# A change to a kernel

A Trainium2 kernel in Tile. Each change is traced through the code before it is run; then its result is given, and at the end why.

## The inputs

From the reference program:

~~~python
D_MODEL = 1024
BATCH = 1
SEQ = 1024
DEPTH = 1
DEC_BATCH = 8
DEC_SEQ = 8
PAST_LEN = 8192
PAGE_SIZE = 128
MIX_WIDTH = D_MODEL
A_GROUPS = 4
A_WIDTH = MIX_WIDTH // 2
A_CH = A_WIDTH // A_GROUPS
CHUNK = 128
R_HEADS = 4
R_WIDTH = MIX_WIDTH - A_WIDTH
R_DK = R_WIDTH // R_HEADS
R_DV = R_WIDTH // R_HEADS
RET_CHUNK = 128
ROPE_BASE = 10000.0
IN_WIDTH = 2 * A_WIDTH + 4 * R_WIDTH
N_MEM = 256
CA_HEADS = 4
CA_DH = D_MODEL // CA_HEADS
PEER_HEADS = 8
PEER_KEYS = 128
PEER_EXPERTS = PEER_KEYS * PEER_KEYS
PEER_TOPK = 16
PEER_DKEY = 256
PEER_DHALF = PEER_DKEY // 2
PEER_BLOCK = 128
ALPHA = (2 * DEPTH) ** 0.25
BETA = (8 * DEPTH) ** -0.25
LN_EPS = 1e-5
kernel_name = 'hybrid_gmlp_retention_peer_step'
_first_inputs = setup_inputs
_narrow_inputs = setup_inputs
~~~

The reference program's inputs, by name, type and shape:

~~~text
x_prompt: float32 [1, 1024, 1024]
x_sample: float32 [8, 8, 1024]
mem_prompt: float32 [1, 256, 1024]
cache_mem_k: float32 [1, 8, 256, 4, 256]
cache_mem_v: float32 [1, 8, 256, 4, 256]
state_ret: float32 [1, 8, 4, 128, 128]
w_in: float32 [1, 1024, 3072]
w_s: float32 [1, 4, 128, 128]
b_s: float32 [1, 4, 128]
gate_ln_g: float32 [1, 4, 128]
gate_ln_b: float32 [1, 4, 128]
ret_gn_g: float32 [1, 4, 128]
ret_gn_b: float32 [1, 4, 128]
w_o: float32 [1, 1024, 1024]
ln1_g: float32 [1, 1024]
ln1_b: float32 [1, 1024]
ca_wq: float32 [1, 1024, 1024]
ca_wk: float32 [1, 1024, 1024]
ca_wv: float32 [1, 1024, 1024]
ca_wo: float32 [1, 1024, 1024]
ln2_g: float32 [1, 1024]
ln2_b: float32 [1, 1024]
peer_wq: float32 [1, 1024, 2048]
peer_subkeys: float32 [1, 8, 2, 128, 128]
peer_u: float32 [1, 16384, 1024]
peer_v: float32 [1, 16384, 1024]
ln3_g: float32 [1, 1024]
ln3_b: float32 [1, 1024]
~~~

## The kernel

This version passes the check below. Parts that the changes do not touch are left out, as marked.

~~~python
from contextlib import ExitStack
import numpy as np
import concourse.bass as bass
import concourse.tile as tile
from concourse import mybir
from concourse._compat import with_exitstack
F32 = mybir.dt.float32
I32 = mybir.dt.int32
U32 = mybir.dt.uint32
AF = mybir.ActivationFunctionType
ALU = mybir.AluOpType
AX = mybir.AxisListType
D = 1024
NT = 8
SMP = 8
KB = 8
QK = 2
ALPHA = 2.0 ** 0.25
EPS = 1e-5
GAM = [1.0 - 2.0 ** (-5.0 - h) for h in range(4)]
BATCHES = [[0], [1, 2], [3, 4], [5, 6], [7, 8]]
NWB = 6
NG = 6
LAG = 4
NFL = 4
NEG = -3.0e38
def rows(t):
    return 64 if t == SMP else 128
C_OFF = {}
def _consts():
    f = np.float32
    i = np.arange(128, dtype=np.float64)
    cols = []
    off = [0]
    def put(name, a):
        a = np.asarray(a, np.float64).astype(f)
        full = np.zeros((128, int(np.prod(a.shape[1:]))), f)
        full[: a.shape[0]] = a.reshape(a.shape[0], -1)
        C_OFF[name] = (off[0], full.shape[1])
        off[0] += full.shape[1]
        cols.append(full)
    put("ident", np.eye(128))
    inv = (f(1.0) / (f(10000.0) ** (np.arange(64, dtype=f) / f(64)))).astype(f)
    pos = np.zeros((9, 128), f)
    for t in range(8):
        pos[t] = np.arange(128) + 128 * t
    pos[8] = 8192 + np.arange(128) % 8
    ang = (pos[:, :, None] * inv[None, None, :]).astype(f)
    global ROT
    ROT = np.ascontiguousarray(np.stack([np.cos(ang), np.sin(ang)], 2).reshape(9, 128, 128).astype(f))
    g = np.array(GAM)
    s = i[:64] % 8
    bb = i[:64] // 8
    put("qd", np.stack([g[None] ** (i[:, None] + 1), np.pad(g[None] ** (s[:, None] + 1), ((0, 64), (0, 0)))], 1))
    put("kd", np.stack([g[None] ** (127 - i[:, None]), np.pad(g[None] ** (7 - s[:, None]), ((0, 64), (0, 0)))], 1))
    m = (i[None, :] >= i[:, None])[:, None, :] * g[None, :, None] ** (-(i[:, None, None] + 1))
    put("mask", m)
    ms = ((s[None, :] >= s[:, None]) & (bb[None, :] == bb[:, None]))[:, None, :] * g[None, :, None] ** (-(s[:, None, None] + 1))
    put("mask_s", ms)
    put("tri", (i[None, :] >= i[:, None]) * 1.0)
    put("tri_s", ((s[None, :] >= s[:, None]) & (bb[None, :] == bb[:, None])) * 1.0)
    put("bm", (bb[:, None] == np.arange(8)[None]) * 1.0)
    put("i16", np.tile(np.arange(16.0)[None], (128, 1)))
    return np.concatenate(cols, 1)
CONST = _consts()
class Weights:
    def __init__(self, nc, pool, seq, src):
        self.nc, self.pool, self.seq, self.src = nc, pool, seq, src
        self.tiles = {}
        self.loaded = 0
        self.done = 0
        self.load()
    def load(self):
        while self.loaded < len(self.seq) and self.loaded < self.done + NWB:
            name, c, q = self.seq[self.loaded]
            w = self.pool.tile([128, QK, 512], F32, name="w", tag="w", bufs=NWB)
            self.nc.sync.dma_start(w, self.src[name][c, q])
            self.tiles[self.loaded] = w
            self.loaded += 1
    def mm(self, i, p, lT, last):
        for k in range(KB):
            u = (KB // QK) * i + k // QK
            self.nc.tensor.matmul(p, lhsT=lT(k), rhs=self.tiles[u][:, k % QK, :], start=k == 0, stop=k == KB - 1)
            if last and k % QK == QK - 1:
                del self.tiles[u]
                self.done += 1
                self.load()
@with_exitstack
def body(ctx: ExitStack, tc: tile.TileContext, a):
    nc = tc.nc
    sb = ctx.enter_context(tc.tile_pool(name="sb", bufs=1))
    ps = ctx.enter_context(tc.tile_pool(name="ps", bufs=1, space=bass.MemoryType.PSUM))
    dr = ctx.enter_context(tc.tile_pool(name="dr", bufs=1, space=bass.MemoryType.DRAM))
    ctx.enter_context(tc.manual_schedule())
    def T(shape, tag, bufs=1, dt=F32):
        return sb.tile(shape, dt, name=tag, tag=tag, bufs=bufs)
    def MM():
        return ps.tile([128, 512], F32, name="mm", tag="mm", bufs=3)
    def SM():
        return ps.tile([128, 512], F32, name="sm", tag="sm", bufs=3)
    def bc(ap1d, n, P=128):
        return bass.AP(tensor=ap1d.tensor, offset=ap1d.offset, ap=[[0, P], [1, n]])
    cst = T([128, CONST.shape[1]], "cst")
    nc.scalar.dma_start(cst, a["const"])
    def C(name, P=128):
        o, n = C_OFF[name]
        return cst[:P, o:o + n]
    ident = C("ident")
    i16 = C("i16")
    qdv = C("qd").rearrange("p (t h) -> p t h", t=2)
    kdv = C("kd").rearrange("p (t h) -> p t h", t=2)
    maskv = C("mask").rearrange("p (h i) -> p h i", h=4)
    maskv_s = C("mask_s").rearrange("p (h i) -> p h i", h=4)
    seq = []
    plan = []
    for bi, batch in enumerate(BATCHES):
        for name, n in (("w_in", 6), ("wk", 2), ("wv", 2), ("w_o", 2), ("wq", 2), ("wo", 2), ("pq", 4)):
            if name in ("wk", "wv") and bi:
# ... lines 119 to 129 left out
    S = T([128, 4, 128], "S")
    gl = T([128, 4, 512], "gl")
    diag = None
    mhalf = T([128, 1], "mhalf")
    nc.vector.memset(mhalf, -0.5)
    def load_small():
        nc.scalar.dma_start(wsT, a["wsT"])
        nc.scalar.dma_start(wsS, a["wsS"])
        nc.scalar.dma_start(bsT, a["bsT"])
        nc.scalar.dma_start(bsS, a["bsS"])
        for j, n in enumerate(("gate_ln_g", "gate_ln_b", "ret_gn_g", "ret_gn_b")):
            nc.scalar.dma_start(gl[:, j, :], bc(a[n], 512))
        nc.vector.tensor_tensor(wsT, wsT, C("tri").unsqueeze(1).to_broadcast([128, 4, 128]), op=ALU.mult)
        nc.vector.tensor_tensor(wsS, wsS, C("tri_s", 64).unsqueeze(1).to_broadcast([64, 4, 64]), op=ALU.mult)
        nc.vector.memset(S, 0.0)
    done = {}
    st = {}
    def stats(src, P, n, tag):
        b = T([128, 2, 6], "bn_" + tag, 2)
        w = min(n, 512)
        for j in range(n // w):
            nc.vector.bn_stats(b[:P, j, :], src[:, j * w:(j + 1) * w])
        mv = T([128, 4], "mv_" + tag, 3)
        nc.vector.bn_aggr(mv[:P, 0:2], b[:P, :n // w, :].rearrange("p a b -> p (a b)"))
        nc.vector.tensor_scalar(mv[:P, 2:3], mv[:P, 1:2], EPS, None, op0=ALU.add)
        nc.gpsimd.tensor_tensor(mv[:P, 2:3], mv[:P, 2:3], mhalf[:P], op=ALU.pow)
        nc.vector.scalar_tensor_tensor(mv[:P, 3:4], mv[:P, 0:1], -1.0, mv[:P, 2:3], op0=ALU.mult, op1=ALU.mult)
        return mv
    def norm(out, src, mv, P):
        nc.scalar.activation(out, src, AF.Identity, bias=mv[:P, 3:4], scale=mv[:P, 2:3])
    def transposes(src, P, n):
        p = SM()
        for j in range(n):
            nc.tensor.transpose(p[:, j * P:(j + 1) * P], src[:P, j * 128:(j + 1) * 128], ident[:P, :P])
        return p
    def post_gate(t, c, p):
        P = rows(t)
# ... lines 167 to 189 left out
    def post_ret(t, h, p):
        P = rows(t)
# ... lines 192 to 211 left out
        nc.scalar.activation(kd, k, AF.Copy, scale=kdv[:P, kind, h:h + 1])
        yield
        tp = SM()
        nc.tensor.transpose(tp[:, 0:P], q, ident[:P, :P])
        nc.tensor.transpose(tp[:, 128:128 + P], k, ident[:P, :P])
        qk = T([128, 2, 128], "g2", 3)
        nc.scalar.activation(qk[:, :, :P], tp[:, :256].rearrange("p (a b) -> p a b", a=2)[:, :, :P], AF.Copy)
        if smp:
            S8 = T([128, 8, 128], "ckv", 3)
            nc.sync.dma_start(S8, a["state"].rearrange("(b h) p e -> h p b e", h=4)[h])
            nc.vector.tensor_copy(st["dg"][:, h % 2, :].rearrange("p (b x) -> p b x", x=72)[:, :, 0:8],
                                  tp[:, :64].rearrange("p (b x) -> p b x", x=8))
            vm = T([128, 8, 128], "ckv", 3)
            nc.vector.tensor_tensor(vm[:64], v.unsqueeze(1).to_broadcast([64, 8, 128]),
                                    C("bm", 64).unsqueeze(2).to_broadcast([64, 8, 128]), op=ALU.mult)
        yield
        ip = SM()
        nc.tensor.matmul(ip[:P, :P], lhsT=qk[:, 1, :P], rhs=qk[:, 0, :P], start=True, stop=True)
        im = T([128, 128], "im", 2)
        nc.vector.tensor_mul(im[:P, :P], ip[:P, :P], (maskv_s if smp else maskv)[:P, h, :])
        yield
        op = SM()
        nc.tensor.matmul(op[:P, :128], lhsT=im[:P, :P], rhs=v, start=True, stop=False)
        if smp:
            for b in range(8):
                nc.tensor.matmul(op[:P, :128], lhsT=st["dg"][:, h % 2, b * 64:b * 64 + 64], rhs=S8[:, b, :],
                                 start=False, stop=b == 7)
            sn = T([128, 8, 128], "ckv", 3)
            for j in range(2):
                kv = SM()
                nc.tensor.matmul(kv, lhsT=kd, rhs=vm[:64, 4 * j:4 * j + 4, :].rearrange("p a b -> p (a b)"),
                                 start=True, stop=True)
                nc.vector.scalar_tensor_tensor(sn[:, 4 * j:4 * j + 4, :].rearrange("p a b -> p (a b)"),
                                               S8[:, 4 * j:4 * j + 4, :].rearrange("p a b -> p (a b)"), GAM[h] ** 8, kv,
                                               op0=ALU.mult, op1=ALU.add)
            nc.scalar.dma_start(a["rs_out"].rearrange("(b h) p e -> h p b e", h=4)[h], sn)
# ... lines 248 to 255 left out
        mv = stats(op[:P, :128], P, 128, "r")
        on = T([128, 128], "on", 2)
# ... lines 258 to 263 left out
    def to_aT(src, t, key):
        P = rows(t)
        aT = T([128, 8, 128], "aT", 3)
        st[key, t] = aT
        for j in range(2):
            p = transposes(src[:, j * 512:(j + 1) * 512], P, 4)
            dst = aT[:, 4 * j:4 * j + 4, :P]
            nc.scalar.activation(dst, p[:, :4 * P].rearrange("p (a b) -> p a b", a=4), AF.Copy)
    def post_cat(t):
        to_aT(st.pop(("cat", t)), t, "catT")
        yield
    def xslice(t):
        return a["xs"] if t == SMP else a["xp"][t * 128:(t + 1) * 128, :]
    def post_res(t, c, p, key, res, which):
        P = rows(t)
# ... lines 279 to 293 left out
        mv = stats(pre[:P], P, 1024, "l")
# ... lines 295 to 298 left out
        if key == "x2":
            x2 = dr.tile([P, 1024], F32, name=f"x2d{t}")
            nc.sync.dma_start(x2, pre[:P])
            done["x2", t] = x2
        else:
            st[key, t] = pre
        yield
        to_aT(pre[:P], t, key + "T")
        yield
    def load_ln(which):
        g = T([128, 2, 1024], "lng", 1)
        for j, n in enumerate("gb"):
            nc.sync.dma_start(g[:, j, :], bc(a[f"ln{which}_{n}"], 1024))
        st["ln", which] = g
    def softmax(sc, P):
# ... lines 314 to 325 left out
    def post_att(t, c, p):
        P = rows(t)
# ... lines 328 to 330 left out
        tp = transposes(qc[:P], P, 4)
# ... lines 332 to 340 left out
        tp = transposes(pr[:P], P, 4)
# ... lines 342 to 347 left out
        for d in range(4):
            for mb in range(2):
                nc.tensor.matmul(cp[:, d * 128:(d + 1) * 128],
                                 lhsT=memv[:, mb, c * 512 + d * 128:c * 512 + (d + 1) * 128],
                                 rhs=pT[:, (d // 2) * 2 + mb, :], start=mb == 0, stop=mb == 1)
        nc.scalar.activation(st["caT", t][:, 4 * c:4 * c + 4, :P], cp[:, :4 * P].rearrange("p (a b) -> p a b", a=4),
                             AF.Copy)
        yield
    def post_att_s(c, p):
        t = SMP
        dg = st["dg"]
        dgv = dg.rearrange("p d (b x) -> p d b x", x=72)[:, :, :, 0:8]
        qc = T([128, 512], "g1", 3)
        nc.scalar.activation(qc[:64], p[:64], AF.Copy, scale=1.0 / 16.0)
        if c == 0:
            st["caT", t] = T([128, 8, 128], "aT", 3)
        tp = transposes(qc[:64], 64, 4)
        qT = T([128, 4, 128], "g2", 3)
        nc.scalar.activation(qT[:, :, :64], tp[:, :256].rearrange("p (a b) -> p a b", a=4), AF.Copy)
        sc = SM()
        for h in range(2):
            nc.vector.tensor_copy(dgv, qT[:, 2 * h:2 * h + 2, :64].rearrange("p d (b x) -> p d b x", x=8))
            for b in range(8):
                kb = T([128, 2, 256], "ckv", 3)
                nc.sync.dma_start(kb, a["ckT"][b, 2 * c + h])
                for j in range(2):
                    nc.tensor.matmul(sc[:64, h * 256:(h + 1) * 256], lhsT=dg[:, j, b * 64:b * 64 + 64], rhs=kb[:, j, :],
                                     start=b == 0 and j == 0, stop=b == 7 and j == 1)
        pr = softmax(sc, 64)
        tp = transposes(pr[:64], 64, 4)
        pT = T([128, 4, 128], "g4", 2)
        nc.scalar.activation(pT[:, :, :64], tp[:, :256].rearrange("p (a b) -> p a b", a=4), AF.Copy)
        cp = SM()
        for h in range(2):
            nc.vector.tensor_copy(dgv, pT[:, 2 * h:2 * h + 2, :64].rearrange("p d (b x) -> p d b x", x=8))
            for b in range(8):
                vb = T([128, 2, 256], "ckv", 3)
                nc.sync.dma_start(vb, a["cv"][b].rearrange("(mb p) d -> p mb d", p=128)[:, :, c * 512 + h * 256:c * 512 + h * 256 + 256])
                for mb in range(2):
                    nc.tensor.matmul(cp[:64, h * 256:(h + 1) * 256], lhsT=dg[:, mb, b * 64:b * 64 + 64], rhs=vb[:, mb, :],
                                     start=b == 0 and mb == 0, stop=b == 7 and mb == 1)
        ca = T([128, 512], "g1", 3)
        nc.scalar.activation(ca[:64], cp[:64], AF.Copy)
        cp = transposes(ca[:64], 64, 4)
        nc.scalar.activation(st["caT", t][:, 4 * c:4 * c + 4, :64], cp[:, :256].rearrange("p (a b) -> p a b", a=4), AF.Copy)
        yield
    def post_peer(t, c, p, sub):
        P = rows(t)
        if c == 0:
            st["eid", t] = T([128, 128], "eid", 2)
            done["gw", t] = T([128, 128], "gw", NFL)
            done["ix", t] = T([128, 128], "ix", NFL, I32)
            done["ixT", t] = T([128, 128], "ixT", NFL, I32)
        q = T([128, 512], "g1", 3)
        nc.scalar.activation(q[:P], p[:P], AF.Copy)
        yield
        tp = transposes(q[:P], P, 4)
        qT = T([128, 4, 128], "g2", 3)
        nc.scalar.activation(qT[:, :, :P], tp[:, :4 * P].rearrange("p (a b) -> p a b", a=4), AF.Copy)
# ... lines 407 to 449 left out
        ij = T([128, 2, 2, 16], "ij", 2)
        siv = sif[:P].rearrange("p (h c) e -> p c h e", c=2)
        for w in range(2):
# ... lines 453 to 456 left out
            for j in range(2):
                nc.vector.tensor_tensor(oh[:P, j], oh[:P, j], siv[:, w, j, :].unsqueeze(1).to_broadcast([P, 16, 16]),
                                        op=ALU.mult)
            nc.vector.tensor_reduce(ij[:P, w], oh[:P], axis=AX.X, op=ALU.add)
        eid = st["eid", t]
        nc.vector.scalar_tensor_tensor(eid[:P, c * 32:(c + 1) * 32].rearrange("p (h e) -> p h e", h=2), ij[:P, 0], 128.0,
                                       ij[:P, 1], op0=ALU.mult, op1=ALU.add)
        nc.vector.tensor_copy(done["ix", t][:P, c * 32:(c + 1) * 32], eid[:P, c * 32:(c + 1) * 32])
        gw = done["gw", t]
        sm = T([128, 4], "smx", 2)
        nc.vector.tensor_scalar(sm[:P, 0:2], fv[:P, :, 0], -1.0, None, op0=ALU.mult)
        for j in range(2):
            nc.scalar.activation(gw[:P, c * 32 + j * 16:c * 32 + j * 16 + 16], fv[:P, j, :], AF.Exp, bias=sm[:P, j:j + 1],
                                 accum_out=sm[:P, 2 + j:3 + j])
        nc.vector.reciprocal(sm[:P, 2:4], sm[:P, 2:4])
        for j in range(2):
            nc.vector.tensor_scalar(gw[:P, c * 32 + j * 16:c * 32 + j * 16 + 16],
                                    gw[:P, c * 32 + j * 16:c * 32 + j * 16 + 16], sm[:P, 2 + j:3 + j], None, op0=ALU.mult)
        done["u", t, c] = True
        yield
        if c == 3:
            tp = SM()
            nc.tensor.transpose(tp[:, :P], eid[:P], ident[:P, :P])
            nc.vector.tensor_copy(done["ixT", t][:, :P], tp[:, :P])
            done["v", t] = True
        yield
    active = []
    def add(t, g):
        active.append((t, g))
        step_all()
    def step_all():
        for e in list(active):
            try:
                next(e[1])
            except StopIteration:
                active.remove(e)
    def drain(t):
        while any(e[0] == t for e in active):
            step_all()
    def post_mem(which, c, mb, p):
        mk = T([128, 512], "g1", 3)
        nc.scalar.activation(mk, p, AF.Copy)
        nc.scalar.dma_start(a["mk_out" if which == "wk" else "mv_out"][mb * 128:(mb + 1) * 128, c * 512:(c + 1) * 512], mk)
        if which == "wv":
            nc.vector.tensor_copy(memv[:, mb, c * 512:(c + 1) * 512], mk)
            yield
            return
        yield
        tp = transposes(mk, 128, 4)
        nc.vector.tensor_copy(memkT[:, 4 * c:4 * c + 4, mb * 128:(mb + 1) * 128], tp.rearrange("p (a b) -> p a b", a=4))
        yield
    W = Weights(nc, sb, seq, a)
    def front():
        memT = [T([128, 8, 128], "ckv", 3) for _ in range(2)]
        for i, (bi, name, c) in enumerate(plan):
            batch = BATCHES[bi]
            if name == "w_in" and c == 0:
                while fin[0] < batch[-1] + 1 - NFL:
                    yield None
                for t in batch:
                    P = rows(t)
                    aT = T([128, 8, 128], "aT", 3)
                    nc.sync.dma_start(aT[:, :, :P], a["xsT"] if t == SMP else a["xpT"][t])
                    st["xT", t] = aT
                    st["cat", t] = T([128, 1024], "nat", 4)
                    st["rot", t] = T([128, 128], "rot", 3)
                    nc.scalar.dma_start(st["rot", t], a["rot"][t])
                if bi == 0:
                    load_small()
                    for mb in range(2):
                        nc.sync.dma_start(memT[mb], a["memT"][mb])
                if SMP in batch:
                    st["dg"] = T([128, 2, 576], "dg")
                    nc.vector.memset(st["dg"], 0.0)
            if name == "pq":
                sub = T([128, 4, 128], "sub", 2)
                nc.sync.dma_start(sub, a["subT"][:, 4 * c:4 * c + 4, :])
            if name == "w_o" and c == 0:
                load_ln(1)
            if name == "wo" and c == 0:
                load_ln(2)
            if name in ("wk", "wv"):
                for mb in range(2):
                    p = MM()
                    W.mm(i, p, lambda k: memT[mb][:, k, :], mb == 1)
                    add("m", post_mem(name, c, mb, p))
                    yield 7.5
                continue
            if name == "wq" and c == 0:
                drain("m")
            for t in batch:
                P = rows(t)
# ... lines 549 to 569 left out
                yield 9.0
        while active:
            step_all()
            yield 3.0
    fin = [0]
    jobs = []
    for t in range(9):
        P = rows(t)
        for k in range(128):
            jobs.append(("u", t, k))
        for r in range(32):
            for c in range(P // 32):
                jobs.append(("v", t, c * 32 + r))
    lng3 = T([128, 2, 1024], "lng3")
    def gathers():
        for j, n in enumerate("gb"):
            nc.sync.dma_start(lng3[:, j, :], bc(a[f"ln3_{n}"], 1024))
        Z = T([128, 16, 64], "Z")
        nc.vector.memset(Z, 0.0)
        bufs = {}
        x2s = {}
        hd = {}
        comb = {}
        wT = {}
        def use(m):
            kind, t, i = jobs[m]
            P = rows(t)
            g = bufs.pop(m)
            if kind == "u":
                if i == 0:
                    hd[t] = T([128, 128], "hd", 1)
                nc.vector.tensor_tensor_reduce(out=g[:P], in0=g[:P], in1=x2s[t][:P], scale=1.0, scalar=0.0, op0=ALU.mult,
                                               op1=ALU.add, accum_out=hd[t][:P, i:i + 1])
                if i == 127:
                    nc.scalar.activation(hd[t][:P], hd[t][:P], AF.Gelu_apprx_tanh)
                    nc.vector.tensor_mul(hd[t][:P], hd[t][:P], done["gw", t][:P])
                    tp = SM()
                    nc.tensor.transpose(tp[:, :P], hd[t][:P], ident[:P, :P])
                    wT[t] = T([128, 128], "wT", 1)
                    nc.vector.tensor_copy(wT[t][:, :P], tp[:, :P])
            else:
                c, r = i // 32, i % 32
                if i == 0:
                    comb[t] = [ps.tile([128, 512], F32, name="cb", tag="cb", bufs=2) for _ in range(2)]
                z = (r % 4) * 4
                if c == 0:
                    nc.vector.tensor_copy(Z[:, z:z + P // 32, 31], wT[t][:, :P].rearrange("p (c r) -> p r c", r=32)[:, r, :])
                for n in range(2):
                    nc.tensor.matmul(comb[t][n][32 * c:32 * c + 32, :], lhsT=Z[:, z + c, 31 - r:63 - r], rhs=g[:, n * 512:(n + 1) * 512],
                                     start=r == 0, stop=r == 31, tile_position=(0, 32 * c))
                if i == P - 1:
                    fin[0] = t + 1
                    y = x2s.pop(t)
                    for n in range(2):
                        nc.vector.scalar_tensor_tensor(y[:P, n * 512:(n + 1) * 512], y[:P, n * 512:(n + 1) * 512], ALPHA,
                                                       comb[t][n][:P], op0=ALU.mult, op1=ALU.add)
                    mv = stats(y[:P], P, 1024, "y")
                    norm(y[:P], y[:P], mv, P)
                    nc.vector.tensor_mul(y[:P], y[:P], lng3[:P, 0, :])
                    nc.vector.tensor_add(y[:P], y[:P], lng3[:P, 1, :])
                    nc.scalar.dma_start(a["ys_out"] if t == SMP else a["yp_out"][t * 128:(t + 1) * 128, :], y[:P])
        for m in range(len(jobs) + LAG):
            if m < len(jobs):
                kind, t, i = jobs[m]
                P = rows(t)
                need = ("u", t, i // 32) if kind == "u" else ("v", t)
                while need not in done:
                    yield None
                if kind == "u" and i == 0:
                    x2s[t] = T([128, 1024], "x2g", 2)
                    nc.sync.dma_start(x2s[t][:P], done["x2", t])
                g = T([128, 1024], "gbuf", NG)
                bufs[m] = g
                if kind == "u":
                    nc.gpsimd.indirect_dma_start(out=g[:P], out_offset=None, in_=a["U"],
                                                 in_offset=bass.IndirectOffsetOnAxis(ap=done["ix", t][:P, i:i + 1], axis=0))
                else:
                    nc.gpsimd.indirect_dma_start(out=g, out_offset=None, in_=a["V"],
                                                 in_offset=bass.IndirectOffsetOnAxis(ap=done["ixT", t][:, i:i + 1], axis=0))
            if m >= LAG:
                use(m - LAG)
            yield 1.5
    clocks = {"f": 0.0, "g": 0.0}
    gens = {"f": front(), "g": gathers()}
    while gens:
        n = min(gens, key=lambda s: clocks[s])
        try:
            d = next(gens[n])
        except StopIteration:
            del gens[n]
# ... lines 660 to 664 left out
def _w(w, n):
    w = w.reshape(KB // QK, QK, 128, n, 512)
    return np.ascontiguousarray(w.transpose(3, 0, 2, 1, 4))
def kernel(**inp):
# ... lines 669 to 673 left out
    A = np.arange(1024).reshape(2, 4, 128)
    R = np.arange(1024, 3072).reshape(4, 4, 128)
    cols = np.concatenate([np.concatenate([A[0, 2 * c], A[0, 2 * c + 1], A[1, 2 * c], A[1, 2 * c + 1]]) for c in range(2)]
                          + [R[:, h].reshape(-1) for h in range(4)])
    ins = {
# ... lines 679 to 690 left out
        "wsS": np.tile(x["w_s"][0][:, :8, :8], (1, 8, 8)).transpose(2, 0, 1),
        "bsT": x["b_s"][0].T,
        "bsS": np.tile(x["b_s"][0][:, :8], (1, 8)).T,
        "subT": x["peer_subkeys"][0].reshape(16, 128, 128).transpose(2, 0, 1),
        "U": x["peer_u"][0],
        "V": x["peer_v"][0],
    }
    for n in ("gate_ln_g", "gate_ln_b", "ret_gn_g", "ret_gn_b", "ln1_g", "ln1_b", "ln2_g", "ln2_b", "ln3_g", "ln3_b"):
        ins[n] = x[n].reshape(-1)
    for n, s, k in (("w_o", "w_o", 2), ("wq", "ca_wq", 2), ("wk", "ca_wk", 2), ("wv", "ca_wv", 2), ("wo", "ca_wo", 2),
                    ("pq", "peer_wq", 4)):
# ... lines 702 to 706 left out
    for n, v in ins.items():
        v = np.ascontiguousarray(v)
        arrays[f"in_{n}_dram"] = v
        args[n] = nc.dram_tensor(f"in_{n}_dram", v.shape, mybir.dt.from_np(v.dtype), kind="ExternalInput").ap()
    for n, s in outs.items():
        args[n] = nc.dram_tensor(f"{n}_dram", s, F32, kind="ExternalOutput").ap()
# ... lines 713 to 720 left out
~~~

## The check

Each version is built for the chip and then run in the instruction-level simulator with its race detector on. The run must end, and the outputs must be finite and agree with the reference within bounds. A version can fail by a data race, a semaphore race, a deadlock, NaN or inf, wrong values, a read of memory that it has not written, or a refusal by the build. The simulator fills memory that was never written with NaN and refuses most reads of bytes that still belong to an earlier tile. Tile gives a tile its slot at its first write; tiles of one tag take their slots in the order in which the code first writes them, while other ready work may be reordered; a deadlock over slots is found when the kernel is built.

## Change 1, to the kernel above

~~~diff
--- before.py
+++ after.py
@@ -5,6 +5,7 @@
 from concourse import mybir
 from concourse._compat import with_exitstack
 F32 = mybir.dt.float32
+F32R = mybir.dt.float32r
 I32 = mybir.dt.int32
 U32 = mybir.dt.uint32
 AF = mybir.ActivationFunctionType
@@ -18,11 +19,15 @@
 ALPHA = 2.0 ** 0.25
 EPS = 1e-5
 GAM = [1.0 - 2.0 ** (-5.0 - h) for h in range(4)]
-BATCHES = [[0], [1, 2], [3, 4], [5, 6], [7, 8]]
-NWB = 6
+BATCHES = [[0], [1, 2], [3, 8], [4, 5], [6, 7]]
+NWB = 5
 NG = 6
-LAG = 4
-NFL = 4
+LAG = 3
+NFL = 5
+GT = [0, 1, 2, 3, 8]
+DT = [4, 5, 6, 7]
+FB = 2
+COST_G = 2.2
 NEG = -3.0e38
 def rows(t):
     return 64 if t == SMP else 128
@@ -60,6 +65,7 @@
     put("tri", (i[None, :] >= i[:, None]) * 1.0)
     put("tri_s", ((s[None, :] >= s[:, None]) & (bb[None, :] == bb[:, None])) * 1.0)
     put("bm", (bb[:, None] == np.arange(8)[None]) * 1.0)
+    put("iota", np.tile(np.arange(128.0)[None], (128, 1)))
     put("i16", np.tile(np.arange(16.0)[None], (128, 1)))
     return np.concatenate(cols, 1)
 CONST = _consts()
@@ -88,25 +94,33 @@
 @with_exitstack
 def body(ctx: ExitStack, tc: tile.TileContext, a):
     nc = tc.nc
-    sb = ctx.enter_context(tc.tile_pool(name="sb", bufs=1))
-    ps = ctx.enter_context(tc.tile_pool(name="ps", bufs=1, space=bass.MemoryType.PSUM))
+    pg = ctx.enter_context(tc.tile_pool(name="pg", bufs=1))
+    pc = ctx.enter_context(tc.tile_pool(name="pc", bufs=1, space=bass.MemoryType.PSUM))
     dr = ctx.enter_context(tc.tile_pool(name="dr", bufs=1, space=bass.MemoryType.DRAM))
     ctx.enter_context(tc.manual_schedule())
+    fctx = ExitStack()
+    sb = fctx.enter_context(tc.tile_pool(name="sb", bufs=1))
+    ps = fctx.enter_context(tc.tile_pool(name="ps", bufs=1, space=bass.MemoryType.PSUM))
     def T(shape, tag, bufs=1, dt=F32):
         return sb.tile(shape, dt, name=tag, tag=tag, bufs=bufs)
+    def TG(shape, tag, bufs=1, dt=F32):
+        return pg.tile(shape, dt, name=tag, tag=tag, bufs=bufs)
     def MM():
         return ps.tile([128, 512], F32, name="mm", tag="mm", bufs=3)
     def SM():
         return ps.tile([128, 512], F32, name="sm", tag="sm", bufs=3)
     def bc(ap1d, n, P=128):
         return bass.AP(tensor=ap1d.tensor, offset=ap1d.offset, ap=[[0, P], [1, n]])
-    cst = T([128, CONST.shape[1]], "cst")
+    cst = TG([128, CONST.shape[1]], "cst")
     nc.scalar.dma_start(cst, a["const"])
     def C(name, P=128):
         o, n = C_OFF[name]
         return cst[:P, o:o + n]
     ident = C("ident")
     i16 = C("i16")
+    iota = C("iota")
+    gsc = dr.tile([16, 128, 128, 32], F32, name="gsc")
+    x2Td = {t: dr.tile([128, 8, 128], F32, name=f"x2T{t}") for t in DT}
     qdv = C("qd").rearrange("p (t h) -> p t h", t=2)
     kdv = C("kd").rearrange("p (t h) -> p t h", t=2)
     maskv = C("mask").rearrange("p (h i) -> p h i", h=4)
@@ -130,7 +144,7 @@
     S = T([128, 4, 128], "S")
     gl = T([128, 4, 512], "gl")
     diag = None
-    mhalf = T([128, 1], "mhalf")
+    mhalf = TG([128, 1], "mhalf")
     nc.vector.memset(mhalf, -0.5)
     def load_small():
         nc.scalar.dma_start(wsT, a["wsT"])
@@ -145,11 +159,11 @@
     done = {}
     st = {}
     def stats(src, P, n, tag):
-        b = T([128, 2, 6], "bn_" + tag, 2)
+        b = TG([128, 2, 6], "bn_" + tag, 2)
         w = min(n, 512)
         for j in range(n // w):
             nc.vector.bn_stats(b[:P, j, :], src[:, j * w:(j + 1) * w])
-        mv = T([128, 4], "mv_" + tag, 3)
+        mv = TG([128, 4], "mv_" + tag, 3)
         nc.vector.bn_aggr(mv[:P, 0:2], b[:P, :n // w, :].rearrange("p a b -> p (a b)"))
         nc.vector.tensor_scalar(mv[:P, 2:3], mv[:P, 1:2], EPS, None, op0=ALU.add)
         nc.gpsimd.tensor_tensor(mv[:P, 2:3], mv[:P, 2:3], mhalf[:P], op=ALU.pow)
@@ -217,11 +231,13 @@
         qk = T([128, 2, 128], "g2", 3)
         nc.scalar.activation(qk[:, :, :P], tp[:, :256].rearrange("p (a b) -> p a b", a=2)[:, :, :P], AF.Copy)
         if smp:
-            S8 = T([128, 8, 128], "ckv", 3)
+            big = T([128, 4096], "big")
+            S8, vm, sn = (big[:, j * 1024:(j + 1) * 1024].rearrange("p (b e) -> p b e", b=8) for j in range(3))
+            dg = big[:, 3072:3648]
+            nc.vector.memset(dg, 0.0)
             nc.sync.dma_start(S8, a["state"].rearrange("(b h) p e -> h p b e", h=4)[h])
-            nc.vector.tensor_copy(st["dg"][:, h % 2, :].rearrange("p (b x) -> p b x", x=72)[:, :, 0:8],
+            nc.vector.tensor_copy(dg.rearrange("p (b x) -> p b x", x=72)[:, :, 0:8],
                                   tp[:, :64].rearrange("p (b x) -> p b x", x=8))
-            vm = T([128, 8, 128], "ckv", 3)
             nc.vector.tensor_tensor(vm[:64], v.unsqueeze(1).to_broadcast([64, 8, 128]),
                                     C("bm", 64).unsqueeze(2).to_broadcast([64, 8, 128]), op=ALU.mult)
         yield
@@ -234,9 +250,8 @@
         nc.tensor.matmul(op[:P, :128], lhsT=im[:P, :P], rhs=v, start=True, stop=False)
         if smp:
             for b in range(8):
-                nc.tensor.matmul(op[:P, :128], lhsT=st["dg"][:, h % 2, b * 64:b * 64 + 64], rhs=S8[:, b, :],
+                nc.tensor.matmul(op[:P, :128], lhsT=dg[:, b * 64:b * 64 + 64], rhs=S8[:, b, :],
                                  start=False, stop=b == 7)
-            sn = T([128, 8, 128], "ckv", 3)
             for j in range(2):
                 kv = SM()
                 nc.tensor.matmul(kv, lhsT=kd, rhs=vm[:64, 4 * j:4 * j + 4, :].rearrange("p a b -> p (a b)"),
@@ -304,6 +319,8 @@
             st[key, t] = pre
         yield
         to_aT(pre[:P], t, key + "T")
+        if key == "x2" and t in DT:
+            nc.sync.dma_start(x2Td[t], st["x2T", t])
         yield
     def load_ln(which):
         g = T([128, 2, 1024], "lng", 1)
@@ -355,7 +372,10 @@
         yield
     def post_att_s(c, p):
         t = SMP
-        dg = st["dg"]
+        big = T([128, 4096], "big")
+        ring = [big[:, j * 512:(j + 1) * 512].rearrange("p (a b) -> p a b", a=2) for j in range(5)]
+        dg = big[:, 2560:3712].rearrange("p (d x) -> p d x", d=2)
+        nc.vector.memset(dg, 0.0)
         dgv = dg.rearrange("p d (b x) -> p d b x", x=72)[:, :, :, 0:8]
         qc = T([128, 512], "g1", 3)
         nc.scalar.activation(qc[:64], p[:64], AF.Copy, scale=1.0 / 16.0)
@@ -368,7 +388,7 @@
         for h in range(2):
             nc.vector.tensor_copy(dgv, qT[:, 2 * h:2 * h + 2, :64].rearrange("p d (b x) -> p d b x", x=8))
             for b in range(8):
-                kb = T([128, 2, 256], "ckv", 3)
+                kb = ring[(8 * h + b) % 5]
                 nc.sync.dma_start(kb, a["ckT"][b, 2 * c + h])
                 for j in range(2):
                     nc.tensor.matmul(sc[:64, h * 256:(h + 1) * 256], lhsT=dg[:, j, b * 64:b * 64 + 64], rhs=kb[:, j, :],
@@ -381,7 +401,7 @@
         for h in range(2):
             nc.vector.tensor_copy(dgv, pT[:, 2 * h:2 * h + 2, :64].rearrange("p d (b x) -> p d b x", x=8))
             for b in range(8):
-                vb = T([128, 2, 256], "ckv", 3)
+                vb = ring[(16 + 8 * h + b) % 5]
                 nc.sync.dma_start(vb, a["cv"][b].rearrange("(mb p) d -> p mb d", p=128)[:, :, c * 512 + h * 256:c * 512 + h * 256 + 256])
                 for mb in range(2):
                     nc.tensor.matmul(cp[:64, h * 256:(h + 1) * 256], lhsT=dg[:, mb, b * 64:b * 64 + 64], rhs=vb[:, mb, :],
@@ -393,11 +413,15 @@
         yield
     def post_peer(t, c, p, sub):
         P = rows(t)
+        dn = t in DT
         if c == 0:
-            st["eid", t] = T([128, 128], "eid", 2)
-            done["gw", t] = T([128, 128], "gw", NFL)
-            done["ix", t] = T([128, 128], "ix", NFL, I32)
-            done["ixT", t] = T([128, 128], "ixT", NFL, I32)
+            st["eid", t] = T([128, 2, 128], "eid", 2)
+            if dn:
+                done["gw", t] = T([128, 128], "gwd", 2)
+            else:
+                done["gw", t] = TG([128, 128], "gw", NFL)
+                done["ix", t] = TG([128, 128], "ix", NFL, I32)
+                done["ixT", t] = TG([128, 128], "ixT", NFL, I32)
         q = T([128, 512], "g1", 3)
         nc.scalar.activation(q[:P], p[:P], AF.Copy)
         yield
@@ -459,9 +483,12 @@
                                         op=ALU.mult)
             nc.vector.tensor_reduce(ij[:P, w], oh[:P], axis=AX.X, op=ALU.add)
         eid = st["eid", t]
-        nc.vector.scalar_tensor_tensor(eid[:P, c * 32:(c + 1) * 32].rearrange("p (h e) -> p h e", h=2), ij[:P, 0], 128.0,
-                                       ij[:P, 1], op0=ALU.mult, op1=ALU.add)
-        nc.vector.tensor_copy(done["ix", t][:P, c * 32:(c + 1) * 32], eid[:P, c * 32:(c + 1) * 32])
+        if dn:
+            nc.vector.tensor_copy(eid[:, :, c * 32:(c + 1) * 32].rearrange("p c (h e) -> p c h e", h=2), ij)
+        else:
+            nc.vector.scalar_tensor_tensor(eid[:P, 0, c * 32:(c + 1) * 32].rearrange("p (h e) -> p h e", h=2), ij[:P, 0],
+                                           128.0, ij[:P, 1], op0=ALU.mult, op1=ALU.add)
+            nc.vector.tensor_copy(done["ix", t][:P, c * 32:(c + 1) * 32], eid[:P, 0, c * 32:(c + 1) * 32])
         gw = done["gw", t]
         sm = T([128, 4], "smx", 2)
         nc.vector.tensor_scalar(sm[:P, 0:2], fv[:P, :, 0], -1.0, None, op0=ALU.mult)
@@ -474,9 +501,33 @@
                                     gw[:P, c * 32 + j * 16:c * 32 + j * 16 + 16], sm[:P, 2 + j:3 + j], None, op0=ALU.mult)
         done["u", t, c] = True
         yield
-        if c == 3:
+        if c == 3 and dn:
             tp = SM()
-            nc.tensor.transpose(tp[:, :P], eid[:P], ident[:P, :P])
+            for j, src in enumerate((eid[:, 0, :], eid[:, 1, :], gw)):
+                nc.tensor.transpose(tp[:, j * 128:(j + 1) * 128], src, ident)
+            kt = T([128, 3, 128], "kt", 2)
+            nc.scalar.activation(kt, tp[:, :384].rearrange("p (a b) -> p a b", a=3), AF.Copy)
+            yield
+            n = DT.index(t)
+            for q in range(4):
+                gs = T([128, 128, 32], "big")
+                for tt in range(0, 32, 4):
+                    g4 = SM()
+                    for r in range(4):
+                        tok = q * 32 + tt + r
+                        oh = T([128, 2, 128], "ohd", 4)
+                        nc.vector.tensor_scalar(oh[:, 0, :], iota, kt[:, 1, tok:tok + 1], None, op0=ALU.is_equal)
+                        nc.vector.tensor_scalar(oh[:, 1, :], iota, kt[:, 0, tok:tok + 1], kt[:, 2, tok:tok + 1],
+                                                op0=ALU.is_equal, op1=ALU.mult)
+                        nc.tensor.matmul(g4[:, r * 128:(r + 1) * 128], lhsT=oh[:, 0, :], rhs=oh[:, 1, :], start=True,
+                                         stop=True)
+                    nc.scalar.activation(gs[:, :, tt:tt + 4].rearrange("p i t -> p t i"),
+                                         g4.rearrange("p (t i) -> p t i", t=4), AF.Copy)
+                    yield
+                nc.sync.dma_start(gsc[4 * n + q], gs)
+        elif c == 3:
+            tp = SM()
+            nc.tensor.transpose(tp[:, :P], eid[:P, 0, :], ident[:P, :P])
             nc.vector.tensor_copy(done["ixT", t][:, :P], tp[:, :P])
             done["v", t] = True
         yield
@@ -507,11 +558,11 @@
         yield
     W = Weights(nc, sb, seq, a)
     def front():
-        memT = [T([128, 8, 128], "ckv", 3) for _ in range(2)]
+        memT = T([128, 2, 8, 128], "big")
         for i, (bi, name, c) in enumerate(plan):
             batch = BATCHES[bi]
             if name == "w_in" and c == 0:
-                while fin[0] < batch[-1] + 1 - NFL:
+                while fin[0] + NFL < sum(1 for x in GT if x <= batch[-1]):
                     yield None
                 for t in batch:
                     P = rows(t)
@@ -523,11 +574,7 @@
                     nc.scalar.dma_start(st["rot", t], a["rot"][t])
                 if bi == 0:
                     load_small()
-                    for mb in range(2):
-                        nc.sync.dma_start(memT[mb], a["memT"][mb])
-                if SMP in batch:
-                    st["dg"] = T([128, 2, 576], "dg")
-                    nc.vector.memset(st["dg"], 0.0)
+                    nc.sync.dma_start(memT, a["memT"].rearrange("m p k t -> p m k t"))
             if name == "pq":
                 sub = T([128, 4, 128], "sub", 2)
                 nc.sync.dma_start(sub, a["subT"][:, 4 * c:4 * c + 4, :])
@@ -538,7 +585,7 @@
             if name in ("wk", "wv"):
                 for mb in range(2):
                     p = MM()
-                    W.mm(i, p, lambda k: memT[mb][:, k, :], mb == 1)
+                    W.mm(i, p, lambda k: memT[:, mb, k, :], mb == 1)
                     add("m", post_mem(name, c, mb, p))
                     yield 7.5
                 continue
@@ -573,61 +620,178 @@
             yield 3.0
     fin = [0]
     jobs = []
-    for t in range(9):
+    for t in GT:
         P = rows(t)
         for k in range(128):
             jobs.append(("u", t, k))
         for r in range(32):
             for c in range(P // 32):
                 jobs.append(("v", t, c * 32 + r))
-    lng3 = T([128, 2, 1024], "lng3")
+    def finish(y, t, lg, lb):
+        P = rows(t)
+        mv = stats(y[:P], P, 1024, "y")
+        norm(y[:P], y[:P], mv, P)
+        nc.vector.tensor_mul(y[:P], y[:P], lg[:P])
+        nc.vector.tensor_add(y[:P], y[:P], lb[:P])
+        nc.scalar.dma_start(a["ys_out"] if t == SMP else a["yp_out"][t * 128:(t + 1) * 128, :], y[:P])
+    def dense():
+        ctx2 = ctx.enter_context(ExitStack())
+        pd = ctx2.enter_context(tc.tile_pool(name="pd", bufs=1))
+        pp = ctx2.enter_context(tc.tile_pool(name="pp", bufs=1, space=bass.MemoryType.PSUM))
+        def TD(shape, tag, bufs=1, dt=F32):
+            return pd.tile(shape, dt, name=tag, tag=tag, bufs=bufs)
+        def split(hi, lo, raw):
+            nc.scalar.activation(hi, raw, AF.Copy)
+            nc.vector.tensor_tensor(lo, raw, hi.bitcast(F32), op=ALU.subtract)
+        nd = len(DT)
+        NB = 128
+        xh = TD([128, 8, nd * 128], "xh", 1, F32R)
+        xl = TD([128, 8, nd * 128], "xl", 1, F32R)
+        raw, Uw, Vw, Gb = {}, {}, {}, {}
+        NR = 2
+        def load_u(i):
+            if i < NB:
+                raw["u", i] = TD([128, 8, 128], "ur", NR)
+                nc.sync.dma_start(raw["u", i], a["Ud"][i])
+        def load_v(i):
+            if i < NB:
+                raw["v", i] = TD([128, 1024], "vr", NR)
+                nc.sync.dma_start(raw["v", i], a["V"][i * 128:(i + 1) * 128, :])
+        def load_g(q):
+            if q < NB // 4:
+                Gb[q] = TD([128, 16, 4, 32], "G", 2)
+                nc.sync.dma_start(Gb[q].rearrange("p g i t -> p g (i t)"),
+                                  gsc[:, :, 4 * q:4 * q + 4, :].rearrange("g p i t -> p g (i t)"))
+        def split_u(i):
+            if i < NB:
+                h, l = TD([128, 8, 128], "uh", 2, F32R), TD([128, 8, 128], "ul", 2, F32R)
+                split(h, l, raw.pop(("u", i)))
+                Uw[i] = (h, l)
+                load_u(i + NR)
+        def split_v(i):
+            if i < NB:
+                h, l = TD([128, 1024], "vh", FB + 1, F32R), TD([128, 1024], "vl", FB + 1, F32R)
+                split(h, l, raw.pop(("v", i)))
+                Vw[i] = (h, l)
+                load_v(i + NR)
+        lg, lb = TD([128, 1024], "lg"), TD([128, 1024], "lb")
+        nc.sync.dma_start(lg, bc(a["ln3_g"], 1024))
+        nc.sync.dma_start(lb, bc(a["ln3_b"], 1024))
+        acc = []
+        for n, t in enumerate(DT):
+            r = TD([128, 1024], "vr", NR)
+            r3 = r.rearrange("p (k t) -> p k t", k=8)
+            nc.sync.dma_start(r3, x2Td[t])
+            split(xh[:, :, n * 128:(n + 1) * 128], xl[:, :, n * 128:(n + 1) * 128], r3)
+            y = TD([128, 1024], "acc", nd)
+            nc.sync.dma_start(y, done["x2", t])
+            acc.append(y)
+        for i in range(NR):
+            load_u(i)
+            load_v(i)
+        load_g(0)
+        load_g(1)
+        split_u(0)
+        split_u(1)
+        A = {}
+        def do_h(i):
+            h, l = Uw.pop(i)
+            p = pp.tile([128, nd * 128], F32, name="h", tag="h", bufs=2)
+            for k in range(8):
+                for j, (w, x) in enumerate(((h, xh), (h, xl), (l, xh))):
+                    nc.tensor.matmul(p, lhsT=w[:, k, :], rhs=x[:, k, :], start=k == 0 and j == 0, stop=k == 7 and j == 2)
+            ga = TD([128, nd * 128], "ga", 2)
+            nc.scalar.activation(ga, p, AF.Gelu_apprx_tanh)
+            nc.vector.tensor_tensor(ga.rearrange("p (g t) -> p g t", t=32), ga.rearrange("p (g t) -> p g t", t=32),
+                                    Gb[i // 4][:, :, i % 4, :], op=ALU.mult)
+            ah, al = TD([128, nd * 128], "ah", 2 * FB, F32R), TD([128, nd * 128], "al", 2 * FB, F32R)
+            split(ah, al, ga)
+            A[i] = (ah, al)
+            if i % 4 == 3:
+                del Gb[i // 4]
+                load_g(i // 4 + 2)
+        for i in range(FB):
+            do_h(i)
+            split_u(i + 2)
+            split_v(i)
+            yield 5.5
+        for f in range(NB // FB):
+            for i in range((f + 1) * FB, (f + 2) * FB):
+                if i < NB:
+                    do_h(i)
+                    split_u(i + 2)
+                    yield 5.5
+            for n, t in enumerate(DT):
+                o = [pp.tile([128, 512], F32, name="o", tag="o", bufs=4) for _ in range(2)]
+                for b in range(FB):
+                    i = f * FB + b
+                    for ia, iv in ((0, 0), (0, 1), (1, 0)):
+                        for j in range(2):
+                            nc.tensor.matmul(o[j], lhsT=A[i][ia][:, n * 128:(n + 1) * 128],
+                                             rhs=Vw[i][iv][:, j * 512:(j + 1) * 512],
+                                             start=b == 0 and ia + iv == 0, stop=b == FB - 1 and ia == 1)
+                for j in range(2):
+                    y = acc[n][:, j * 512:(j + 1) * 512]
+                    nc.vector.scalar_tensor_tensor(y, y, ALPHA if f == 0 else 1.0, o[j], op0=ALU.mult, op1=ALU.add)
+                if f == NB // FB - 1:
+                    finish(acc[n], t, lg, lb)
+                if n == nd - 1:
+                    for b in range(FB):
+                        del A[f * FB + b], Vw[f * FB + b]
+                        split_v((f + 1) * FB + b)
+                yield 2.8
+    def main():
+        yield from front()
+        fctx.close()
+        yield from dense()
     def gathers():
-        for j, n in enumerate("gb"):
-            nc.sync.dma_start(lng3[:, j, :], bc(a[f"ln3_{n}"], 1024))
-        Z = T([128, 16, 64], "Z")
+        Z = TG([128, 16, 64], "Z")
         nc.vector.memset(Z, 0.0)
         bufs = {}
         x2s = {}
         hd = {}
         comb = {}
         wT = {}
+        fl = {}
         def use(m):
             kind, t, i = jobs[m]
             P = rows(t)
             g = bufs.pop(m)
             if kind == "u":
                 if i == 0:
-                    hd[t] = T([128, 128], "hd", 1)
+                    hd[t] = TG([128, 128], "hd", 1)
                 nc.vector.tensor_tensor_reduce(out=g[:P], in0=g[:P], in1=x2s[t][:P], scale=1.0, scalar=0.0, op0=ALU.mult,
                                                op1=ALU.add, accum_out=hd[t][:P, i:i + 1])
                 if i == 127:
                     nc.scalar.activation(hd[t][:P], hd[t][:P], AF.Gelu_apprx_tanh)
                     nc.vector.tensor_mul(hd[t][:P], hd[t][:P], done["gw", t][:P])
-                    tp = SM()
+                    tp = pc.tile([128, 512], F32, name="cb", tag="cb", bufs=2)
                     nc.tensor.transpose(tp[:, :P], hd[t][:P], ident[:P, :P])
-                    wT[t] = T([128, 128], "wT", 1)
+                    wT[t] = TG([128, 128], "wT", 1)
                     nc.vector.tensor_copy(wT[t][:, :P], tp[:, :P])
             else:
                 c, r = i // 32, i % 32
                 if i == 0:
-                    comb[t] = [ps.tile([128, 512], F32, name="cb", tag="cb", bufs=2) for _ in range(2)]
+                    comb[t] = [pc.tile([128, 512], F32, name="cb", tag="cb", bufs=2) for _ in range(2)]
                 z = (r % 4) * 4
                 if c == 0:
                     nc.vector.tensor_copy(Z[:, z:z + P // 32, 31], wT[t][:, :P].rearrange("p (c r) -> p r c", r=32)[:, r, :])
                 for n in range(2):
                     nc.tensor.matmul(comb[t][n][32 * c:32 * c + 32, :], lhsT=Z[:, z + c, 31 - r:63 - r], rhs=g[:, n * 512:(n + 1) * 512],
                                      start=r == 0, stop=r == 31, tile_position=(0, 32 * c))
+                if i == P - 16:
+                    fl[t] = TG([128, 1024], "fy")
+                    nc.sync.dma_start(fl[t][:P], done["x2", t])
                 if i == P - 1:
-                    fin[0] = t + 1
-                    y = x2s.pop(t)
+                    fin[0] += 1
+                    y = fl.pop(t)
+                    lg, lb = TG([128, 1024], "gbuf", NG), TG([128, 1024], "gbuf", NG)
+                    nc.sync.dma_start(lg, bc(a["ln3_g"], 1024))
+                    nc.sync.dma_start(lb, bc(a["ln3_b"], 1024))
                     for n in range(2):
                         nc.vector.scalar_tensor_tensor(y[:P, n * 512:(n + 1) * 512], y[:P, n * 512:(n + 1) * 512], ALPHA,
                                                        comb[t][n][:P], op0=ALU.mult, op1=ALU.add)
-                    mv = stats(y[:P], P, 1024, "y")
-                    norm(y[:P], y[:P], mv, P)
-                    nc.vector.tensor_mul(y[:P], y[:P], lng3[:P, 0, :])
-                    nc.vector.tensor_add(y[:P], y[:P], lng3[:P, 1, :])
-                    nc.scalar.dma_start(a["ys_out"] if t == SMP else a["yp_out"][t * 128:(t + 1) * 128, :], y[:P])
+                    finish(y, t, lg, lb)
         for m in range(len(jobs) + LAG):
             if m < len(jobs):
                 kind, t, i = jobs[m]
@@ -636,9 +800,9 @@
                 while need not in done:
                     yield None
                 if kind == "u" and i == 0:
-                    x2s[t] = T([128, 1024], "x2g", 2)
+                    x2s[t] = TG([128, 1024], "x2g", 1)
                     nc.sync.dma_start(x2s[t][:P], done["x2", t])
-                g = T([128, 1024], "gbuf", NG)
+                g = TG([128, 1024], "gbuf", NG)
                 bufs[m] = g
                 if kind == "u":
                     nc.gpsimd.indirect_dma_start(out=g[:P], out_offset=None, in_=a["U"],
@@ -648,9 +812,9 @@
                                                  in_offset=bass.IndirectOffsetOnAxis(ap=done["ixT", t][:, i:i + 1], axis=0))
             if m >= LAG:
                 use(m - LAG)
-            yield 1.5
+            yield COST_G
     clocks = {"f": 0.0, "g": 0.0}
-    gens = {"f": front(), "g": gathers()}
+    gens = {"f": main(), "g": gathers()}
     while gens:
         n = min(gens, key=lambda s: clocks[s])
         try:
@@ -694,6 +858,7 @@
         "subT": x["peer_subkeys"][0].reshape(16, 128, 128).transpose(2, 0, 1),
         "U": x["peer_u"][0],
         "V": x["peer_v"][0],
+        "Ud": x["peer_u"][0].reshape(128, 128, 8, 128).transpose(0, 3, 2, 1),
     }
     for n in ("gate_ln_g", "gate_ln_b", "ret_gn_g", "ret_gn_b", "ln1_g", "ln1_b", "ln2_g", "ln2_b", "ln3_g", "ln3_b"):
         ins[n] = x[n].reshape(-1)
~~~

### Trace

1. The diff by hunk.
 - Constants: `F32R`, `BATCHES` with 8 moved beside 3, `NWB` 5, `LAG` 3, `NFL` 5, `GT`/`DT`, `FB`; constant `iota`.
 - Pools: `pg`, `pc` stay open; `sb`, `ps` move to `fctx`. `gsc` and `x2Td` are DRAM tiles. `cst`, `mhalf`, `bn_`, `mv_` move to `pg`.
 - `post_ret`, `post_att_s`, `memT`: `ckv` tiles and `st["dg"]` become views of one tile of tag `big`, one slot.
 - `post_res`: stores `x2T` for `DT`.
 - `post_peer`: `eid` has two planes; for `DT`, one-hot matmuls fill `gs` (tag `big`) through `SM` banks, then DMA to `gsc`.
 - `front`: new wait on `fin`, one `memT` load.
 - `dense`: pools `pd`, `pp`, split float32r products. `main`: front, close, dense.
 - `gathers`: tags in `pg`/`pc`, tile `fy`, `lg`/`lb` from `gbuf`. Input `Ud`.

2. PSUM count. In the front, `mm` 3 + `sm` 3 + `cb` 2 = 8 banks. In dense, `h` 2 + `o` 4 + `cb` 2 = 8. The Trainium skill gives 8 banks of 2 KiB per partition, and each tile is at most 512 fp32. It fits.

3. Space in the second phase. `pd`: `xh`, `xl` 32 KiB; `ur`, `vr` 16; `G` 16; `uh`, `ul` 16; `vh`, `vl` 24; `lg`, `lb` 8; `acc` 16; `ga` 4; `ah`, `al` 16: 148 KiB. `pg` is about 50 KiB: `gbuf` 24, `cst` 5, index and weight tiles 7.5, `x2g`, `fy`, `Z` 12, small ones the rest. About 198 KiB of 208. The front's total cannot be formed, since lines 119 to 129 are left out.

4. Does the new front wait stall? Batch 2 is [3, 8]; `sum(1 for x in GT if x <= 8)` is 5, and `fin[0] + 5 < 5` is false. It never waits, and five `gw`/`ix`/`ixT` slots cover five tiles.

5. Do `lg`, `lb` in `gbuf` run out of slots? At `use(m - 3)` the live tiles are those of m-3, m-2, m-1 and m: four. The two more make six, which is `NG`. The count closes.

6. `cb` with two slots also serves the transpose at `i == 127`. Its copy to `wT` follows at once, and `comb[t]` is created afterwards; the preceding tile's `comb` was read at its `i == P - 1`, earlier in the code. No cycle there.

7. Index order in the dense path. `kt[:, 1]` holds the second key and gives the partition of `g4`; `kt[:, 0]` gives column i. `Ud` becomes (i1, d, k, i2), so `do_h(i)` yields rows i2 for first key i. `Gb[i // 4][:, :, i % 4, :]` has group 4n+q and token t, so column n*128 + q*32 + t matches `xh`. `V` rows i*128 onward match i2. Values agree.

8. Four `start=True` groups in one `g4` bank: each is one complete matmul to its own 128 columns. The Trainium skill says that the start flag clears bits over the bank, not data, so finished columns survive.

9. `big` in `post_ret` for tile 8. Head h creates `big` in one step and last uses it two steps later (the store of `sn`). Heads of tile 8 are two `add` calls apart, since tile 3 is added between. In the shared step, `list(active)` runs the older head first, so head h's store is traced before head h+1's memset of the new `big`. The one slot suffices. `post_att_s` runs in one step, and `memT` is last read in batch 0. Those uses close.

10. `big` in `post_peer`. Can two generators hold it at once? Batch 3 is [4, 5], both in `DT`. For `pq`, c = 3, the loop `for t in batch` produces the product of tile 4, then of tile 5, and each generator goes through `add`, which calls `step_all`. The calls themselves are in lines 549 to 569, left out. The generator of tile 5 thus starts one step behind tile 4's, with equal yields.
 For each q: `gs = T([128, 128, 32], "big")`, then eight passes of `tt`, each ending in `yield`, and only then `nc.sync.dma_start(gsc[4 * n + q], gs)`. The tile is therefore open over eight steps.

11. First trips by hand, with a4 and a5 for tiles 4 and 5.
 - Step s: a4 makes its `gs` and writes tt = 0 from its `g4` number 0.
 - Step s+1: a4 writes tt = 4; a5 makes its own `gs` and its number 0 `g4`, then traces the activation that first writes `gs`.
 - That write needs the slot of `big`. `bufs` defaults to 1, so the slot comes free only after a4's DMA to `gsc`, which needs a4's groups 2 to 7.
 On ScalarE in code order, a4's group 2 comes after a5's blocked first write. With the code order kept, as `tc.manual_schedule()` asks, this is a cycle.

12. Does reordering of ready work escape? Suppose a4's activations may pass a5's. `SM` has three banks, first written in code order: a4 g2, a5 g1, a4 g3, a5 g2, a4 g4. a5's g0, g1 and g2 each stay held, since only its blocked activations read them. After a5 g2 all three `sm` slots belong to a5. a4 g4 then has no bank, yet a4 needs g4 to g7 before its DMA can free `big`. The cycle `big` → a4 g4 → `sm` → a5's activation → `big` closes this way also.

13. Could something printed separate the two generators? `drain(t)` would, were it called for tile 4 between the two products; the printed drain call is only `drain("m")` at `wq`. The next batch [6, 7] repeats the same pattern. Only an unseen line could part them.

14. Remaining places. `fctx.close()` comes after `while active: step_all()`, and `gathers` uses only `pg`/`pc`, so no later first write goes to a closed pool. In dense, each `split_v` follows the last read of the old `vh` in code, and `FB + 1` slots cover it. `G`'s third load follows its `del`. These close.

15. Weighing: no fault of value, space or PSUM turned up in the printed lines. The finding in steps 10 to 12 holds in code order and under reordering alike, and comes up while slots are assigned, before any simulated value. The forecast is a deadlock over the single `big` slot between the `gs` tiles of tiles 4 and 5.

Verdict before the run: it deadlocks (chance of passing: 12 in 100).

### Result

The version deadlocked.

~~~text
DeadlockException: Deadlock detected!
Tile w_9948 (needed by I-9949, InstDMACopy from kernel.py::83) is waiting for a slot of tag 'w' (without tag= or offset=, a tile's tag is its name) of pool 'sb' (bufs=5); all of that tag's slots are held by w_9529, w_9706, w_9710, w_9714, w_9718.
Tile big_9738 (needed by I-9756, InstActivation from kernel.py::524) is waiting for a slot of tag 'big' (without tag= or offset=, a tile's tag is its name) of pool 'sb' (bufs=1); all of that tag's slots are held by big_9625.
Tile sm_9779 (needed by I-9780, InstMatmult from kernel.py::229) is waiting for a slot of tag 'sm' (without tag= or offset=, a tile's tag is its name) of pool 'ps' (bufs=3); all of that tag's slots are held by sm_9739, sm_9757, sm_9775.
Tile gbuf_9822 (needed by I-9825, InstDMACopy from kernel.py::811) is waiting for a slot of tag 'gbuf' (without tag= or offset=, a tile's tag is its name) of pool 'pg' (bufs=6); all of that tag's slots are held by gbuf_9684, gbuf_9691, gbuf_9697, gbuf_9803, gbuf_9809, gbuf_9816.
If the tiles on a line above must be live at the same time, raise bufs= for their tag or give some of them another tag.
  line 878, in kernel: with _tile.TileContext(nc) as tc:
~~~

## Trying a fix

Steps 10 and 11 found this: `big_9738`, first written by I-9756 at line 524, waits for `big_9625` with `bufs=1`. Unlike step 12, line 229 puts `sm_9779` in `post_ret`. A repair must finish one `gs` generator before the next, at the `pq` loop, without a second 16 KiB slot.

~~~diff
--- before.py
+++ after.py
@@ -594,4 +594,8 @@
             for t in batch:
                 P = rows(t)
+                if name == "pq" and c == 3 and t in DT:
+                    while active:
+                        step_all()
+                        yield 3.0
                 if c == 0:
                     if name == "w_o":
~~~

Before each last `pq` product of a dense tile, every open generator ends, so the store of the older `gs` is traced before the next `gs` is written; tile 5 against tile 6 is covered too. No slot or byte is added. The remaining risk is a fault in `dense`, such as its float32r views, which the deadlock hid, or an unseen line that binds state around the new yields. Chance of passing: 66 in 100.

The patched version passed the check.

The run confirms that running every generator to its end before a dense tile's last `pq` product clears the deadlock; the patched version was not run on a chip. It cures the fault but adds more order than needed: tile 4's last product also waits, although no `gs` is open then, and the whole of tile 4's fill is traced before tile 5's last product. "A repair must finish one `gs` generator before the next, at the `pq` loop" is too strong: a wait inside `post_peer` before `gs` is another place.

## Why change 1 failed

A tile of a tag holds its slot from its first write to its last use; the message and the stated behaviour of Tile give this rule. With one slot, the uses that the older tile still needs must be able to finish while the first write of the next tile waits; here they stand behind that write, as step 11 shows. Tracing the older tile's last use first is the simple way to ensure this. Before the change no tag `big` existed, and `post_peer` filled no such tile across yields, so two open generators could not block each other there.

On a chip. The build stops while the instructions are being ordered, so no program exists and nothing reaches a chip.

The trace in hindsight. The forecast was right, by the true cause. Steps 10 and 11 decided it: one `big` slot, open across yields, the second tile one group behind; the ids agree.

Step 12 is incomplete in its list of `SM` tiles, before "After a5 g2 all three `sm` slots belong to a5". Of the holders, sm_9739 is the second tile's; sm_9775 has only three ids before sm_9779, too few for an 18-id group, and fits `ip` in `post_ret`. sm_9757 is likely `post_ret`'s too. The step overlooked these other generators.

The deadlock settles the doubt of steps 10 and 13 about left-out lines: nothing parted the two tiles. The patched version parts them at a printed place and passes. Step 9 also rested on such lines, and the message bears it out: big_9625, made in a later batch than tile 8's, already holds the slot, so the earlier `big` tiles had been given it and had freed it. The pass also bears out step 14.

To carry over. When a tile of a one-slot tag is filled across yields of a generator, check whether a second generator can first write that tag before the first one's last use is traced, and count what its blocked write holds up.
